# A change to a kernel

A Trainium2 kernel in Tile. Each change is traced through the code before it is run; then its result is given, and at the end why.

## The inputs

From the reference program:

~~~python
D_MODEL = 1024
BATCH = 1
SEQ = 1024
DEPTH = 2
GRID_W = 64
CTX_LEN = 256
MIX_WIDTH = D_MODEL
N_MIXERS = 4
GROUP_WIDTH = MIX_WIDTH // N_MIXERS
HEAD_DIM = 64
RWKV_HEADS = GROUP_WIDTH // HEAD_DIM
DECAY_LORA = 64
ICLR_LORA = 64
GATE_LORA = 128
READ_COLS = GATE_LORA + GROUP_WIDTH
STATE_COLS = 2 * GROUP_WIDTH + 2 * DECAY_LORA + 2 * ICLR_LORA
RWKV_COLS = READ_COLS + STATE_COLS
POOL_WINDOWS = (2, 4, 8, 16)
POOL_GROUP_DIM = GROUP_WIDTH // len(POOL_WINDOWS)
FOURIER_GROUPS = 4
FOURIER_GROUP_DIM = GROUP_WIDTH // FOURIER_GROUPS
CONV_WIDTH = 31
N_IN = RWKV_COLS + GROUP_WIDTH + GROUP_WIDTH + 2 * GROUP_WIDTH
D_FF = -(-8 * D_MODEL // (3 * 256)) * 256
RMS_EPS = 1e-6
GN_EPS = 64e-5
LN_EPS = 1e-5
POS_BASE = 10000.0
kernel_name = 'hybrid_rwkv7_pool_fnet_conformer_dit'
~~~

The reference program's inputs, by name, type and shape:

~~~text
x: float32 [1, 1024, 1024]
c: float32 [1, 1024]
ctx: float32 [1, 256, 1024]
c_ctx: float32 [1024]
w_mod: float32 [2, 1024, 6144]
b_mod: float32 [2, 6144]
norm1_g: float32 [2, 1024]
norm2_g: float32 [2, 1024]
w_in: float32 [2, 1024, 2176]
w_out: float32 [2, 1024, 1024]
rwkv_mu_prev: float32 [2, 1152]
rwkv_mu_next: float32 [2, 1152]
rwkv_w0: float32 [2, 2, 256]
rwkv_w2: float32 [2, 2, 64, 256]
rwkv_a0: float32 [2, 2, 256]
rwkv_a2: float32 [2, 2, 64, 256]
rwkv_g2: float32 [2, 128, 256]
rwkv_k_k: float32 [2, 256]
rwkv_k_a: float32 [2, 256]
rwkv_r_k: float32 [2, 4, 64]
rwkv_gn_w: float32 [2, 256]
rwkv_gn_b: float32 [2, 256]
pool_w: float32 [2, 4, 64, 64]
pool_scale: float32 [2, 256]
fourier_w: float32 [2, 256, 256]
conv_dw_w: float32 [2, 31, 256]
conv_dw_b: float32 [2, 256]
conv_ln_g: float32 [2, 256]
conv_ln_b: float32 [2, 256]
conv_pw: float32 [2, 256, 256]
ffn_w_in: float32 [2, 1024, 5632]
ffn_w_out: float32 [2, 2816, 1024]
final_norm_g: float32 [1024]
~~~

## The kernel

This version passes the check below. Parts that the changes do not touch are left out, as marked.

~~~python
import math
from contextlib import contextmanager
import numpy as np
import concourse.bass as bass
from concourse import mybir
F32 = mybir.dt.float32
F32R = mybir.dt.float32r
AF = mybir.ActivationFunctionType
ALU = mybir.AluOpType
PSUM = bass.MemoryType.PSUM
DRAM = bass.MemoryType.DRAM
L = 2
D = 1024
T = 1024
TC = 256
NK = 8
NIN = 17
G = 256
NFF = 22
GRID_W = 64
TBS = [("x", 0, 512), ("x", 512, 512), ("c", 0, 256)]
EC = math.exp(-0.5)
PASS = 1e-3 / 2.4
GAPS = 14
MLAG = 4
CLAG = (4, 1, 2)
SIDE = 0
SOLVE = 4
TAPS = 8
FPRI = 0
CPRI = 0
BPRI = 0
RPRI = 0
POOLSOLVE = 0
PREPG = 8
WRING = 3
F2 = 8
M2 = 4
T2 = 73
OUTACT = 0
POOLLO = 1
SPRI = 1000
PSLOW = 0
OLAG = 4
SIDEP = 2
MODP = 2
MK = 7
FR = 'c2'
FILL = ((2.6, 1.2, 0.9), (2.3, 1.0, 0.9))
LA = 2
NC = 14
SHP = ()
ORD = (1, 0)
EARLY = 0
RB = 1
OFILL = (1.0, 0.3, 0.8, 1.0)
LOP = (0, 2, 4)
SPV = ('11', 'T1', 'T2')
FF2 = ((0, 4), (4, 8), (8, 12), (12, 16), (16, 18), (18, 22))
POOL_W = (2, 4, 8, 16)
CB_GL, CB_R, CB_K, CB_V, CB_W, CB_A, CB_POOL, CB_FOUR, CB_CA, CB_CB = 0, 1, 3, 5, 7, 8, 9, 11, 13, 15
PV = [("n1g", 8), ("n2g", 8), ("bmod", 48), ("mup", 9), ("mun", 9), ("w0", 4), ("a0", 4), ("kk", 2), ("ka", 2),
      ("rk", 2), ("gnw", 2), ("gnb", 2), ("psc", 2), ("dwb", 2), ("lng", 2), ("lnb", 2), ("dww", 62)]
PV_OFF, _o = {}, 0
for _n, _w in PV:
    PV_OFF[_n] = _o
    _o += _w
PV_N = _o
CV = [("ident", 128), ("id64", 64), ("ones", 128), ("blk", 128), ("hs", 512), ("mask", 128), ("c64", 128), ("s64", 128), ("pinv", 2),
      ("pedge", 32), ("eps", 4), ("altcol", 2), ("tinit", 256)]
CV_OFF, _o = {}, 0
for _n, _w in CV:
    CV_OFF[_n] = _o
    _o += _w
CV_N = _o
def tile_hybrid_dit(tc, I, out, dbg=None, nlayers=L):
    nc = tc.nc
    from contextlib import ExitStack
    es = ExitStack()
    with es:
        cpool = es.enter_context(tc.tile_pool(name="cpool", bufs=1))
        big = es.enter_context(tc.tile_pool(name="big", bufs=1))
        pps = es.enter_context(tc.tile_pool(name="pps", bufs=1, space=PSUM))
        dr = es.enter_context(tc.tile_pool(name="dr", bufs=1, space=DRAM))
        K = _Kernel(tc, nc, cpool, big, pps, dr, I, out, dbg)
        K.run(nlayers)
class _Kernel:
    NB = {"t2": T2, "f2": F2, "c2": 10, "cp": 2, "m2": M2, "ps": 2, "pb": 2, "pc": 2, "pf": 2}
    NG = 6
    def __init__(s, tc, nc, cpool, big, pps, dr, I, out, dbg):
        s.tc, s.nc, s.cpool, s.big, s.pps, s.dr, s.I, s.out, s.dbg = tc, nc, cpool, big, pps, dr, I, out, dbg
        s.n = s.ngp = s.ndense = 0
        s.lo_eng = nc.vector
    def nm(s, base):
        s.n += 1
        return f"{base}{s.n}"
    def t2(s, dt=F32, tag="t2"):
        return s.big.tile([128, 512], dt, tag=tag, name=s.nm(tag + "_"), bufs=s.NB[tag])
    def f2(s, dt=F32):
        return s.t2(dt, "f2")
    def g(s):
        return s.big.tile([128, 128], F32, tag="g", name=s.nm("g_"), bufs=s.NG)
    def ps(s, tag="ps"):
        return s.pps.tile([128, 512], F32, tag=tag, name=s.nm(tag + "_"), bufs=s.NB[tag])
    def gps(s):
        s.ngp += 1
        return s.ps(("ps", "pc", "pb")[s.ngp % 3])
    def rows(s, nrow, segs, tag="t2"):
        res = [[None, None, None] for _ in range(nrow)]
        for r in res:
            if "x" in segs:
                r[0], r[1] = s.t2(tag=tag), s.t2(tag=tag)
        if "c" in segs:
            for a in range(0, nrow, 2):
                t = s.t2(tag=tag)
                for b in range(min(2, nrow - a)):
                    res[a + b][2] = t[:, b * 256:(b + 1) * 256]
        return res
    def act_row(s, segs):
        r = [None, None, None]
        for i, (seg, o, n) in enumerate(TBS):
            if seg not in segs:
                continue
            if seg == "x":
                r[i] = (s.t2(F32R), s.t2(F32R))
            else:
                t = s.t2(F32R)
                r[i] = (t[:, 0:256], t[:, 256:512])
        return r
    def mm(s, o, l, r, start, stop):
        s.nc.tensor.matmul(o, l, r, start=start, stop=stop)
    @contextmanager
    def low(s, by=40000):
        s.tc.cur_priority += by
        yield
        s.tc.cur_priority -= by
    def dump(s, name, ap, off=0):
        if s.dbg and name in s.dbg:
            w = ap.shape[-1]
            s.nc.sync.dma_start(s.dbg[name][:, off:off + w], ap)
    def lab(s, x):
        s.label = x
        if s.dbg is not None:
            s.dbg.setdefault("_labs", []).append((s.nc.cur_bb.bb.instructions[-1].name, x))
    def consts(s):
        nc = s.nc
        s.fg = s.cpool.tile([128, 8], F32, name="fg")
        s.cc = s.cpool.tile([128, 8, 2], F32, name="cc")
        nc.sync.dma_start(s.cc, s.I["cc"])
        s.sc = s.cpool.tile([128, 8, 2], F32, name="sc")
        nc.scalar.activation(s.sc, s.cc, AF.Silu)
        s.pv = [s.cpool.tile([128, PV_N], F32, name=f"pv{l}") for l in range(L)]
        cv = s.cpool.tile([128, CV_N], F32, name="cv")
        s.C = {n: cv[:, CV_OFF[n]:CV_OFF[n] + w] for n, w in CV}
        nc.sync.dma_start(cv, s.I["cv"])
        for l in range(L):
            nc.sync.dma_start(s.pv[l], s.I["pv"][l])
        nc.sync.dma_start(s.fg, s.I["fg"])
        s.mod = [s.cpool.tile([128, 2, 48], F32, name=f"mod{l}") for l in range(L)]
        s.dv = []
        for l in range(L):
            d = s.cpool.tile([128, 85], F32, name=f"dv{l}")
            t = s.cpool.tile([128, 9], F32, name=f"dvt{l}")
            nc.vector.tensor_tensor(t, s.P(l, "mup"), s.P(l, "mun"), ALU.add)
            nc.vector.tensor_scalar(d[:, 0:9], t, -1.0, 1.0, ALU.mult, ALU.add)
            nc.vector.tensor_scalar(d[:, 9:11], s.P(l, "ka"), -1.0, 1.0, ALU.mult, ALU.add)
            nc.vector.tensor_scalar(d[:, 11:13], s.P(l, "kk"), -0.5, None, ALU.mult)
            for j, (n, w) in enumerate((("w0", 4), ("a0", 4), ("ka", 2))):
                nc.vector.tensor_scalar(d[:, 13 + 4 * j:13 + 4 * j + w], s.P(l, n), 0.5, None, ALU.mult)
            nc.vector.tensor_scalar(d[:, 23:85], s.P(l, "dww"), 0.5, None, ALU.mult)
            s.dv.append(d)
        s.A = [s.cpool.tile([128, 2, 2, 8], F32, name=f"A{l}") for l in range(L)]
    def P(s, l, n, j=None):
        o = PV_OFF[n]
        w = dict(PV)[n]
        return s.pv[l][:, o:o + w] if j is None else s.pv[l][:, o + j:o + j + 1]
    def mod_tile(s, l, j, half, k, tag):
        w = s.t2(tag=tag if l or j > 1 or k < MK else "m2")
        s.nc.sync.dma_start(w, s.I["wmod"][l, 2 * j + half, k // 2][:, (k % 2) * 512:(k % 2 + 1) * 512])
        return w
    def mod_done(s, l, j, half, pt, nt):
        nc = s.nc
        o = j * 8 + half * 4
        nc.vector.tensor_tensor(
            s.mod[l][:, 0:nt, o:o + 4],
            pt[:, 0:4 * nt].rearrange("p (b t) -> p t b", t=nt),
            s.P(l, "bmod")[:, o:o + 4].unsqueeze(1).broadcast_to([128, nt, 4]), ALU.add)
        if j in (1, 4):
            ni = 0 if j == 1 else 1
            g = s.P(l, "n1g" if ni == 0 else "n2g")
            for t in range(nt):
                nc.vector.scalar_tensor_tensor(s.A[l][:, t, ni, half * 4:half * 4 + 4], s.mod[l][:, t, o:o + 4], 1.0,
                                               g[:, half * 4:half * 4 + 4], ALU.add, ALU.mult)
    def mod_pe(s, l, j, half, tag="m2"):
        nc = s.nc
        s.lab("mod")
        ps = s.ps("pf")
        for k in range(8):
            s.mm(ps[0:2, :], s.sc[:, k, :], s.mod_tile(l, j, half, k, tag), k == 0, k == 7)
            yield 2048 * PASS
        row = s.t2(tag=tag)
        nc.scalar.copy(row[0:2, :], ps[0:2, :])
        yield 0
        pt = s.ps("pf")
        for b in range(4):
            s.mm(pt[:, 2 * b:2 * b + 2], row[0:2, b * 128:(b + 1) * 128], s.C["ident"][0:2, 0:2], True, True)
        s.mod_done(l, j, half, pt, 2)
        yield 2048 * PASS
    def mod_sum(s, l, j, half, dve, lag=0, tag="t2", atag=None):
        nc = s.nc
        nt = 1 if l == L - 1 and j > 1 else 2
        acc = [s.t2(tag=atag or tag) for _ in range(nt)]
        for k in range(8):
            s.lab("mod")
            w = s.mod_tile(l, j, half, k, tag)
            for t in range(nt):
                sc = s.sc[:, k, t:t + 1]
                if dve and k:
                    nc.vector.scalar_tensor_tensor(acc[t], w, sc, acc[t], ALU.mult, ALU.add)
                elif dve:
                    nc.vector.tensor_scalar(acc[t], w, sc, None, ALU.mult)
                elif k:
                    x = s.t2(tag=tag)
                    nc.scalar.activation(x, w, AF.Copy, scale=sc)
                    nc.gpsimd.tensor_tensor(acc[t], acc[t], x, ALU.add)
                else:
                    nc.scalar.activation(acc[t], w, AF.Copy, scale=sc)
            if not dve and PSLOW:
                yield
            yield
        for _ in range(lag):
            yield 1
        s.lab("mod")
        pt = s.ps("pf")
        for b in range(4):
            for t in range(nt):
                s.mm(pt[:, nt * b + t:nt * b + t + 1], acc[t][:, b * 128:(b + 1) * 128], s.C["ones"][:, 0:1], True, True)
        s.mod_done(l, j, half, pt, nt)
    def mod_step(s):
        s.nmod += 1
        if s.nmod % MODP == 0:
            for m in list(s.mods):
                x = next(m, 0)
                if x == 0:
                    s.mods.remove(m)
                elif x is None:
                    break
    def wsplit(s, raw, tag="f2", eng=None):
        hi, lo = [s.t2(F32R, tag)[:, :raw.shape[-1]] for _ in range(2)]
        s.split(raw, hi, lo, eng)
        return hi, lo
    def wload(s, src, lo=0, hi=1024, tag="f2", eng=None, rtag="m2"):
        r = []
        for o in range(lo, hi, 512):
            w = min(512, hi - o)
            raw = s.t2(tag=rtag)[:, :w]
            s.nc.sync.dma_start(raw, src[:, o:o + w])
            hl = s.wsplit(raw, tag, eng)
            r += [tuple(x[:, i * 128:(i + 1) * 128] for x in hl) for i in range(w // 128)]
        return r
    def wload2(s, src, cb, f0):
        raw = s.t2(tag="m2")
        s.nc.sync.dma_start(raw.rearrange("p (c n) -> p c n", c=2),
                            src[cb:cb + 2, :, f0 * 128:f0 * 128 + 256].rearrange("c p n -> p c n"))
        hl = s.wsplit(raw)
        return [[tuple(x[:, (2 * c + i) * 128:(2 * c + i + 1) * 128] for x in hl) for i in range(2)] for c in range(2)]
    def gemm(s, ps, w, acts, n):
        last = len(acts) - 1
        for i, ((wh, wl), (ah, al)) in enumerate(zip(w, acts)):
            s.mm(ps[:, :n], wh, ah, i == 0, False)
            s.mm(ps[:, :n], wh, al, False, False)
            s.mm(ps[:, :n], wl, ah, False, i == last)
    def split(s, src, hi, lo, eng=None):
        s.nc.scalar.copy(hi, src)
        (eng or s.lo_eng).tensor_tensor(lo, src, hi.bitcast(F32), ALU.subtract)
    def rstd_g(s, parts, n, nch, epscol, heads, ptag, tiles):
        nc = s.nc
        w = n // 4
        lhs = s.C["blk"][:, 48:80] if heads else s.C["ones"][:, 0:32]
        if len(parts) > 2:
            ps = s.ps(ptag)
        for j, a in enumerate(parts):
            sq = tiles(j)
            nc.scalar.activation(sq[:, :n], a, AF.Square)
            if len(parts) > 2:
                for g in range(4):
                    s.mm(ps[32 * g:32 * g + 32, :w], lhs, sq[:, g * w:(g + 1) * w], j == 0, j == len(parts) - 1)
            elif j:
                nc.vector.tensor_tensor(acc[:, :n], acc[:, :n], sq[:, :n], ALU.add)
            else:
# ... lines 291 to 305 left out
    def rstd(s, *a):
        g = s.rstd_g(*a)
        while True:
            try:
                next(g)
            except StopIteration as e:
                return e.value
    def norm_r(s, h, tb, tag="ps", sq="t2"):
        return s.rstd([h[k][tb] for k in range(NK)], TBS[tb][2], D, 0, False, tag, lambda j: s.t2(tag=sq))
    def norm_tb(s, l, ni, h, tb, act, r=None):
        if r is None:
            r = s.norm_r(h, tb)
        for _ in s.norm_g(l, ni, h, tb, act, r):
            pass
    def norm_g(s, l, ni, h, tb, act, r):
        nc = s.nc
        t = 0 if TBS[tb][0] == "x" else 1
        shj = 0 if ni == 0 else 3
        for k in range(NK):
            hi, lo = act[k][tb]
            sh = s.mod[l][:, t, shj * 8 + k:shj * 8 + k + 1]
            xn = s.t2(tag="c2")[:, :lo.shape[-1]]
            nc.vector.scalar_tensor_tensor(xn, h[k][tb], s.A[l][:, t, ni, k:k + 1], r, ALU.mult, ALU.mult)
            nc.scalar.activation(hi, xn, AF.Identity, bias=sh)
            nc.vector.scalar_tensor_tensor(lo, xn, sh, hi.bitcast(F32), ALU.add, ALU.subtract)
            yield k
    def shift(s, l, cb, u, o):
        nc = s.nc
        mp, mn, c0 = s.P(l, "mup", cb), s.P(l, "mun", cb), s.dv[l][:, cb:cb + 1]
        for tb, (seg, _, n) in enumerate(TBS):
            if u[tb] is None:
                continue
            nc.scalar.activation(o[tb], u[tb], AF.Identity, scale=c0)
            nc.vector.scalar_tensor_tensor(o[tb][:, 1:n], u[tb][:, 0:n - 1], mp, o[tb][:, 1:n], ALU.mult, ALU.add)
            nc.vector.scalar_tensor_tensor(o[tb][:, 0:n - 1], u[tb][:, 1:n], mn, o[tb][:, 0:n - 1], ALU.mult, ALU.add)
        if u[0] is not None:
            nc.vector.scalar_tensor_tensor(o[1][:, 0:1], u[0][:, 511:512], mp, o[1][:, 0:1], ALU.mult, ALU.add)
            nc.vector.scalar_tensor_tensor(o[0][:, 511:512], u[1][:, 0:1], mn, o[0][:, 511:512], ALU.mult, ALU.add)
    def dense(s, l, cb, acts, segs, tag="pf"):
        w = s.wload(s.I["win"][l, cb])
        s.u = u = s.rows(1, segs)[0]
        for tb in range(3):
            if u[tb] is not None:
                yield from s.dense_tb(w, u, acts, tb, tag)
# ... lines 350 to 362 left out
    def first(s, l):
        F = _Rwkv()
        F.w = [s.wload(s.I["win"][l, cb], tag="t2" if l else "f2", rtag="m2" if l else FR) for cb in (CB_W, CB_A)]
        F.u = [s.rows(1, ("x", "c"))[0] for _ in range(2)]
        return F
    def first_tb(s, F, acts, tb):
        s.lab("first")
        for b in range(2):
            for _ in s.dense_tb(F.w[b], F.u[b], acts, tb, "pf"):
                pass
    def spill(s, rows, dst):
        for tb, (_, o, n) in enumerate(TBS):
            if rows[tb] is not None:
                s.nc.sync.dma_start(dst[:, 512 * tb:512 * tb + n], rows[tb])
    def conv1(s, l, R, acts, segs, tag):
        nc = s.nc
        R.hc = []
        for b in range(2):
# ... lines 381 to 388 left out
            d = s.dr.tile([128, 1280], F32, name=s.nm("hc"))
# ... lines 390 to 392 left out
    def rest(s, l, R, acts, segs):
# ... lines 394 to 399 left out
        for b in range(2):
            s.lab("pool1")
            yield from s.dense(l, CB_POOL + b, acts, segs)
            d = s.dr.tile([128, 1280], F32, name=s.nm("pu"))
# ... lines 404 to 418 left out
    BLOCKS = [("x", 0, 352), ("x", 352, 352), ("x", 704, 320), ("c", 0, 256)]
    def window(s, src, seg, o, m, halo, tag):
        n, base = (1024, 0) if seg == "x" else (256, 1024)
        w = s.t2(tag=tag)
        lo, hi = max(o - halo, 0), min(o + m + halo, n)
        a, b = lo - o + halo, hi - o + halo
        if a:
            s.nc.gpsimd.memset(w[:, 0:a], 0.0)
        if b < m + 2 * halo:
            s.nc.gpsimd.memset(w[:, b:m + 2 * halo], 0.0)
        s.nc.sync.dma_start(w[:, a:b], src[:, base + lo:base + hi])
        return w
    def conv2(s, l, R, segs, swB, ymix):
        nc = s.nc
        while not R.conv1:
            yield
        for seg, o, m in s.BLOCKS:
# ... lines 436 to 486 left out
    def ystore(s, k, o, y, ymix):
        s.nc.sync.dma_start(ymix[k][:, o:o + y.shape[-1]], y)
        s.dump(f"y{k}", y, o)
    def pool(s, l, R, segs, swA, ymix):
        nc = s.nc
        while not R.pool1:
            yield
        for b in range(2):
            for seg, o, m_ in s.BLOCKS:
# ... lines 496 to 499 left out
                W = m_ + 16
# ... lines 501 to 533 left out
    def four1(s, R, b, u, segs):
        nc = s.nc
        for seg in segs:
            H = 512 if seg == "x" else 128
# ... lines 538 to 543 left out
            R.eo[seg, b] = e = s.dr.tile([128, 2 * H], F32, name=s.nm("eo"))
            nc.sync.dma_start(e[:, 0:H], ev)
            nc.sync.dma_start(e[:, H:2 * H], od)
    def four2(s, R, segs, swB, ymix):
# ... lines 548 to 557 left out
        for seg in segs:
            s.lab("four2")
            n = 1024 if seg == "x" else 256
            H = n // 2
# ... lines 562 to 588 left out
            nc.sync.dma_start(altr[0:1, 0:H], s.I["alt" + seg])
            ac = 0 if seg == "x" else 1
            altcol = s.C["altcol"][:, ac:ac + 1]
            ps = s.ps("pf")
            for b in range(2):
                for ti in range(nt):
                    s.mm(ps[:, b:b + 1], z[ti][:, b * 128:(b + 1) * 128], altcol, ti == 0, False)
                s.mm(ps[:, b:b + 1], zm[0:1, b * 128:(b + 1) * 128], altcol[0:1, :], False, True)
                yield 0.2 * nt + 0.2
            pm = zm[:, 256:258]
            nc.scalar.copy(pm, ps[:, 0:2])
            cs = []
            for part in range(2):
                pb = [s.ps("pf"), s.ps("pf")]
                for ti in range(nt):
                    tab = s.t2(tag="m2")
                    nc.sync.dma_start(tab[:, :H], s.I["dft" + seg][ti][:, part * H:(part + 1) * H])
                    for b in range(2):
                        s.mm(pb[b][:, :H], z[ti][:, part * 256 + b * 128:part * 256 + (b + 1) * 128], tab[:, 0:H],
                             ti == 0, part == 1 and ti == nt - 1)
                        yield H * 4 * PASS
                for b in range(2):
                    if part == 0:
                        s.mm(pb[b][:, :H], zm[0:1, b * 128:(b + 1) * 128], altr[0:1, 0:H], False, True)
                        c_ = t_()
                        nc.scalar.copy(c_[:, :H], pb[b][:, :H])
                        cs.append(c_)
                        yield H * 4 * PASS
                        continue
                    if seg == "x":
                        y0, y1 = t_(), t_()
                    else:
                        yt = t_()
                        y0, y1 = yt[:, 0:128], yt[:, 128:256]
                    nc.vector.tensor_tensor(y0[:, 0:H], cs[b][:, :H], pb[b][:, :H], ALU.subtract)
                    nc.vector.tensor_tensor(y1[:, H - 1:0:-1], cs[b][:, 1:H], pb[b][:, 1:H], ALU.add)
                    nc.scalar.copy(y1[:, 0:1], pm[:, b:b + 1])
                    if seg == "x":
                        s.ystore(4 + b, 0, y0, ymix)
                        s.ystore(4 + b, 512, y1, ymix)
                    else:
                        s.ystore(4 + b, 1024, yt[:, 0:256], ymix)
    def shifted(s, l, cb, u, segs):
        o = s.rows(1, segs)[0]
        s.shift(l, cb, u, o)
        return o
    def rwkv1(s, l, R, first, acts, segs, segs_r, swA, ymix, start):
        nc = s.nc
        both = ("x", "c")
        R.l, R.segs_r, R.swA, R.ymix = l, segs_r, swA, ymix
        R.store, R.rings = {}, {}
        R.rows = {n: s.dr.tile([128, 2, 1280], F32, name=s.nm("rw")) for n in ("wa", "k", "kn", "r", "v")}
        R.gl = s.dr.tile([128, 1280], F32, name=s.nm("rw"))
        def weave(g):
            for _ in g:
                for a in list(late):
                    if next(a, 0) == 0:
                        late.remove(a)
                s.mod_step()
                if s.nmod % SIDEP == 0:
                    s.weave.step()
        def pr(cb, segs):
            weave(s.dense(l, cb, acts, segs, "pc"))
            return s.shifted(l, cb, s.u, segs)
        def knorm(b, k):
            for tb, (seg, _, n) in enumerate(TBS):
                s.lab("knorm")
                sq, r = s.t2(), s.t2()
                nc.scalar.activation(sq[:, :n], k[tb], AF.Square, scale=s.P(l, "kk", b))
                w = n // 4
                yield
                yield
                ps = s.ps("pb")
                for g in range(4):
                    s.mm(ps[32 * g:32 * g + 32, :w], s.C["blk"][:, 48:80], sq[:, g * w:(g + 1) * w], True, True)
                nc.scalar.activation(r[:, :w], ps[:, :w], AF.Sqrt)
                nc.vector.tensor_scalar(r[:, :w], r[:, :w], 1e-12, None, ALU.max)
                nc.vector.reciprocal(r[:, :w], r[:, :w])
                yield
                yield
                yield
                ps = s.ps("pb")
                for g in range(4):
                    s.mm(ps[:, g * w:(g + 1) * w], s.C["hs"][:, g * 128:(g + 1) * 128], r[:, :w], True, True)
                nc.vector.scalar_tensor_tensor(sq[:, :n], k[tb], s.dv[l][:, 11 + b:12 + b], ps[:, :n], ALU.mult, ALU.mult)
                nc.sync.dma_start(R.rows["kn"][:, b, 512 * tb:512 * tb + n], sq[:, :n])
        late = []
        s.mods, s.nmod = [] if l else [s.mod_sum(l, j, half, half, 4) for j in range(2, 6) for half in range(2)], 0
        for b, u in enumerate(first.u):
            o = s.shifted(l, (CB_W, CB_A)[b], u, both)
            if b == 0:
                for a in o:
                    nc.scalar.activation(a, a, AF.Tanh)
            s.spill(o, R.rows["wa"][:, b, :])
        start()
        weave(s.conv1(l, R, acts, segs, "pc"))
        for b in range(2):
            s.lab("rwkvproj")
            k = pr(CB_K + b, both)
            s.spill(k, R.rows["k"][:, b, :])
            late.append(knorm(b, k))
        for b in range(2):
            s.spill(pr(CB_R + b, segs_r), R.rows["r"][:, b, :])
        assert not late
        R.smask = s.t2()
        nc.gpsimd.memset(R.smask, 1.0)
        nc.gpsimd.memset(R.smask.rearrange("p (c t) -> p c t", t=64)[:, :, 0:1], 0.0)
    def rwkv2(s, R, fill):
        hss = [("c", i) for i in range(2)] + [("x", i) for i in range(8)]
        N = len(hss)
        F = [s.stage(R, *h) for h in hss]
        W = s.weave
        W.filler = fill
        tx = {}
        for it in range(-3, N):
            while it == -1 and not R.rest2:
                W.fill(1.0)
            if it == -1 and POOLLO:
                s.lo_eng = s.nc.gpsimd
            ch = iter(())
            if it >= 0:
                if it + 1 < N:
                    s.states(R, F[it + 1])
                ch = s.chain(R, F[it], F[it + 1] if it + 1 < N else None)
            for g in range(GAPS):
                if g == 0:
                    if 0 <= it + 1 < N:
                        if it == -1:
                            s.states(R, F[0])
                            for h in range(2):
                                s.nc.gpsimd.memset(F[0].VS[h][64 * h:64 * h + 64, :], 0.0)
                        tb_ = W.start(s.front_b(R, F[it + 1]), -BPRI)
                    if it >= 1 and F[it - 1].rd:
                        W.start(s.finish(R, F[it - 1]), RPRI)
                if g == GAPS // 2 and 0 <= it + 2 < N:
                    F[it + 2].v = s.slices(R, "v", F[it + 2], "v")
                if g == max(PREPG - 8, 0) and it + 3 < N:
                    s.loads(R, F[it + 3])
                if g == PREPG and it + 3 < N:
                    tp = W.start(s.prep(R, F[it + 3]))
                if g == (PREPG + 8) % 16:
                    j = it + 2 + (PREPG < 8)
                    if 0 <= j < N:
                        tx[j] = W.start(s.inner(R, F[j]))
                with s.low(-CPRI):
                    W.next(ch, None)
                W.step()
                W.fill(FILL[R.l][min(max(it + 2, 0), 2)])
            for _ in ch:
                pass
            for t in (tb_ if 0 <= it + 1 < N else None, tx.get(it + 2), tp if it + 3 < N else None):
                W.drain(t)
        s.lo_eng = s.nc.vector
        if F[-1].rd:
            W.start(s.finish(R, F[-1]))
        while W.live:
            W.step()
            W.fill(FILL[R.l][2])
    def rg(s, R, name, depth, tag="t2"):
        ring = R.rings.setdefault(name, [[], 0])
        if len(ring[0]) < depth:
            ring[0].append(s.t2(tag=tag))
        ring[1] += 1
        return ring[0][(ring[1] - 1) % depth]
    def stage(s, R, seg, i):
        F = _Rwkv()
        F.seg, F.i, F.ne = seg, i, (2 if seg == "c" else 8)
        F.e = [i, F.ne - 1 - i]
        F.off = 1024 if seg == "c" else 0
        F.rd = seg in R.segs_r
        return F
    def slices(s, R, name, F, ring):
        v = s.rg(R, ring, 1).rearrange("q (b d t) -> q b d t", b=2, d=2)
        for d in range(2):
            o = F.off + 128 * F.e[d]
            s.nc.sync.dma_start(v[:, :, d, :], R.rows[name][:, :, o:o + 128])
        return v
    def loads(s, R, F):
        F.wa, F.k, F.kn = [s.slices(R, n, F, n) for n in ("wa", "k", "kn")]
        if F.rd:
            F.r = s.slices(R, "r", F, "r")
    @staticmethod
    def nat(v, b, d, rev=True):
        return v[:, b, d, ::-1] if d and rev else v[:, b, d, :]
    def prep(s, R, F):
        nc = s.nc
        l = R.l
        rd, nat = F.rd, s.nat
        dp = lambda t_: t_.rearrange("q (d p t) -> q d p t", d=2, p=2)
        s.lab(f"rprep.{F.seg}{F.i}")
        sg, av = s.rg(R, "sg", 1), s.rg(R, "av", 1)
        for d in range(2):
            s.lab(f"rprep.{F.seg}{F.i}")
            ps = s.ps()
            for j, wt in enumerate((R.swA[0][:, 256:512], R.swA[1][:, 0:256])):
                for p in range(2):
                    o = (2 * j + p) * 128
                    s.mm(ps[:, o:o + 128], wt[64 * d:64 * d + 64, p * 128:(p + 1) * 128], nat(F.wa, j, d)[64 * d:64 * d + 64, :], True, True)
            for j, (dst, bias) in enumerate(((sg, 13), (av, 17))):
                for p in range(2):
                    o, b = (2 * j + p) * 128, bias + 2 * d + p
                    nc.scalar.activation(dp(dst)[:, d, p, :], ps[:, o:o + 128], AF.Tanh, scale=0.5, bias=s.dv[l][:, b:b + 1])
            if d == 0:
                yield
        for dst in (sg, av):
            nc.gpsimd.tensor_scalar(dst, dst, 1.0, 1.0, ALU.mult, ALU.add)
        yield
        s.lab(f"rprep.{F.seg}{F.i}")
        iP, Pt, kd = s.rg(R, "iP", 1), s.rg(R, "Pt", 1), sg
        F.Pt = Pt
        nc.vector.tensor_tensor_scan(iP, R.smask, sg, 0.0, ALU.mult, ALU.add)
        nc.scalar.activation(Pt, iP, AF.Exp, scale=-0.5 * EC)
        nc.scalar.activation(iP, iP, AF.Exp, scale=0.5 * EC)
        F.PC = s.big.tile([128, 8], F32, tag="pcs", name=s.nm("pcs"), bufs=5)
        nc.gpsimd.tensor_scalar(F.PC, Pt.rearrange("q (u t) -> q u t", t=64)[:, :, 63], 1.0, 0.0, ALU.mult, ALU.add)
        for p in range(2):
            nc.scalar.activation(dp(kd)[:, :, p, :], dp(av)[:, :, p, :], AF.Identity, scale=s.dv[l][:, 21 + p:22 + p], bias=s.dv[l][:, 9 + p:10 + p])
        yield
        F.KR = [s.rg(R, f"KR{d}", 4) for d in range(2)]
        F.BK = BK = [s.rg(R, f"BK{d}", 1) for d in range(2)]
        for d in range(2):
            s.lab(f"rprep.{F.seg}{F.i}")
            KRv = F.KR[d].rearrange("q (c p j t) -> q c p j t", c=2, p=2, j=2)
            for p in range(2):
                kn = nat(F.kn, p, d)
                nc.vector.tensor_tensor(dp(kd)[:, d, p, :], dp(kd)[:, d, p, :], nat(F.k, p, d), ALU.mult)
                nc.gpsimd.tensor_tensor(dp(av)[:, d, p, :], dp(av)[:, d, p, :], kn, ALU.mult)
                k2, P2 = [a.rearrange("q (c t) -> q c t", c=2) for a in (kn, dp(Pt)[:, d, p, :])]
                nc.vector.scalar_tensor_tensor(KRv[:, :, p, 0, 1:64], k2[:, :, 1:64], -2.0, P2[:, :, 0:63], ALU.mult, ALU.mult)
                nc.gpsimd.tensor_scalar(KRv[:, :, p, 0, 0:1], k2[:, :, 0:1], -2.0, 0.0, ALU.mult, ALU.add)
                if rd:
                    nc.vector.tensor_tensor(KRv[:, :, p, 1, :], nat(F.r, p, d).rearrange("q (c t) -> q c t", c=2), P2, ALU.mult)
            BKv = BK[d].rearrange("q (c p j t) -> q p c j t", c=2, p=2, j=2)
            cv = lambda t_: t_.rearrange("q (d p c t) -> q d p c t", d=2, p=2, c=2)[:, d]
            for h in range(2):
                rows = slice(64 * h, 64 * h + 64)
# ... lines 825 to 828 left out
        if rd:
# ... lines 830 to 832 left out
            R.store["k", F.seg, F.i] = s.dr.tile([128, 512], F32, name=s.nm("ks"))
# ... lines 834 to 839 left out
    def inner(s, R, F):
        nc = s.nc
        BK = F.BK
        N = 128 if F.rd else 64
        F.W = [[s.rg(R, f"W{h}{d}", WRING) for d in range(2)] for h in range(2)]
        Ad = s.dr.tile([2, 2, 4, 2, 32, 32], F32, name=s.nm("Ad"))
        for d in range(2):
            for h in range(2):
# ... lines 848 to 852 left out
                W = F.W[h][d].rearrange("q (u n) -> q u n", n=128)
# ... lines 854 to 877 left out
        U = s.g()
        def at(t, o, *dims):
            return bass.AP(t.tensor, t.offset + o, [t.ap[0], *dims])
        for a in range(2):
            e, x = (nc.vector, nc.gpsimd)[a], As[a][:, :]
            D = lambda o, *dims: at(x, 16 * a + o, [132, 4], *dims)
# ... lines 884 to 891 left out
        T_ = Tt[:, :]
# ... lines 893 to 910 left out
        Td = s.dr.tile([2, 8, 2, 32, 32], F32, name=s.nm("Td"))
# ... lines 912 to 919 left out
    def states(s, R, F):
        F.VS, F.UV = [[s.rg(R, f"{n}{h}", 2) for h in range(2)] for n in ("VS", "UV")]
# ... lines 922 to 983 left out
    def chain(s, R, F, nxt):
        nc = s.nc
        own = [slice(0, 64), slice(64, 128)]
        PH = [(p, h) for p in range(2) for h in range(2)]
# ... lines 988 to 991 left out
        for c in range(2):
            wu = lambda p: (c * 2 + p) * 128
            G_ = [None, None]
            for step in range(4):
                for d in range(2):
# ... lines 997 to 999 left out
                    VSn, co = (F.VS, ut(0) + 128) if c == 0 else (nxt.VS if nxt else None, d * 256)
                    if (step == 2 and not VSn) or (step == 3 and not F.rd):
                        continue
                    ps = s.ps("pc")
# ... lines 1004 to 1033 left out
    def finish(s, R, F):
# ... lines 1035 to 1039 left out
        if F.i < F.ne // 2:
            R.store["y", F.seg, F.i] = s.dr.tile([128, 512], F32, name=s.nm("yb"))
# ... lines 1042 to 1078 left out
        lab()
        for d in range(2):
            for p in range(2):
                nc.vector.tensor_tensor(dp(ks)[:, d, p, :], dp(ps)[:, d, p, :], v_[:, p, d, :], ALU.mult)
        nc.vector.tensor_tensor(y, y, ks, ALU.add)
        ps = s.ps("pb")
        for d in range(2):
            for p in range(2):
                s.mm(dp(ps)[:, d, p, :], R.swA[0][:, p * 128:(p + 1) * 128], gl[:, d, :], True, True)
        yield
        lab()
        nc.vector.tensor_tensor(y, y, ps, ALU.mult)
        for d in range(2):
            to = F.off + 128 * F.e[d]
            for p in range(2):
                nc.sync.dma_start(R.ymix[p][:, to:to + 128], dp(y)[:, d, p, :])
                s.dump(f"y{p}", dp(y)[:, d, p, :], to)
        if F.seg == "c":
            R.ctx = True
    def run(s, nlayers):
        nc = s.nc
        s.consts()
        h = s.rows(NK, ("x", "c"))
        pos = s.t2()
        nc.sync.dma_start(pos[:, 0:320], s.I["pos"])
        def load(tb, k):
            seg, o, n = TBS[tb]
            nc.sync.dma_start(h[k][tb], s.I["xT"][:, k, 512 * tb:512 * tb + n])
            if seg == "c":
                return
            hv = h[k][tb].rearrange("p (r c) -> p r c", c=GRID_W)
            if k < 4:
                r0 = k * 16 + o // 64
                pe = pos[:, r0:r0 + 8].unsqueeze(2).broadcast_to([128, 8, 64])
            else:
                pe = pos[:, k * 64 - 192:k * 64 - 128].unsqueeze(1).broadcast_to([128, 8, 64])
            nc.vector.tensor_tensor(hv, hv, pe, ALU.add)
        mods = [s.mod_pe(0, 1, 0, "t2"), s.mod_sum(0, 1, 1, True, tag="t2"), s.mod_pe(0, 0, 0, "t2"), s.mod_sum(0, 0, 1, False, tag="t2")]
        for k in range(NK):
            for g in mods:
                next(g)
        for k in range(NK):
            load(0, k)
        s.lab("norm1")
        r = [s.norm_r(h, 0, sq="c2")]
        first = s.first(0)
        for g in mods:
            for _ in g:
                pass
        s.lab("norm1")
        for tb in (1, 2):
            for k in range(NK):
                load(tb, k)
        acts = [s.act_row(("x", "c")) for _ in range(NK)]
        for tb in range(3):
            s.lab("norm1")
            s.norm_tb(0, 0, h, tb, acts, r[tb])
            if not tb:
                r += [s.norm_r(h, tb, "pc", "c2") for tb in (1, 2)]
            s.first_tb(first, acts, tb)
        for l in range(nlayers):
            last = l == L - 1
            segs = ("x",) if last else ("x", "c")
            tbs = [tb for tb in range(3) if TBS[tb][0] in segs]
            swA, swB = [s.t2(), s.t2()], [s.t2(), s.t2()]
            ymix = [s.dr.tile([128, 1280], F32, name=s.nm("ymix")) for k in range(NK)]
            ho = [s.dr.tile([128, 1280], F32, name=s.nm("ho")) for k in range(NK)]
            hd = [s.dr.tile([128, 1280], F32, name=s.nm("hd")) for _ in range(NK)]
            def start(h=h):
                for i in range(2):
                    nc.sync.dma_start(swA[i], s.I["swA"][l][:, i * 512:(i + 1) * 512])
                    nc.sync.dma_start(swB[i], s.I["swB"][l][:, i * 512:(i + 1) * 512])
                for tb in tbs:
                    for k in range(NK):
                        n = TBS[tb][2]
                        nc.sync.dma_start(hd[k][:, 512 * tb:512 * tb + n], h[k][tb])
            hid = [s.dr.tile([128, 1280], F32, name=s.nm("hid")) for _ in range(NFF)]
            h2, acts2 = [[None] * 3 for _ in range(NK)], [[None] * 3 for _ in range(NK)]
            if True:
                s.lab("rwkvproj")
                R = _Rwkv()
                R.conv1 = R.pool1 = R.rest2 = R.sided = R.ctx = False
                def fill():
                    for x in s.rest(l, R, acts, segs):
                        s.mod_step()
                        yield x
                    assert not s.mods
                    R.rest2 = True
                    yield from s.four2(R, segs, swB, ymix)
                    while not R.sided or not (last or R.ctx):
                        yield None
                    for tb in tbs[::-1]:
                        yield from s.outp(l, tb, hd, ho, ymix)
                    if not last:
                        yield from norm2c()
                        for f in range(NC):
                            yield from s.ffn1_ctx(l, f, [a[2] for a in acts2], hid[f])
                def norm2c():
                    for _ in range(2):
                        yield
                    s.lab("norm2")
                    hc = s.rows(NK, ("c",))
                    for k in range(NK):
                        h2[k][2] = hc[k][2]
                        nc.sync.dma_start(hc[k][2], ho[k][:, 1024:1280])
                    yield
                    r = yield from s.rstd_g([h2[k][2] for k in range(NK)], 256, D, 0, False, "ps", lambda j: s.t2())
                    for k in range(NK):
                        acts2[k][2] = s.act_row(("c",))[2]
                    for _ in s.norm_g(l, 1, h2, 2, acts2, r):
                        if _ % 2:
                            yield
                def side():
                    yield from s.conv2(l, R, segs, swB, ymix)
                    yield from s.pool(l, R, segs, swA, ymix)
                    while len(s.weave.tails):
                        yield
                    R.sided = True
                s.weave = _Weave(s, None)
                s.weave.start(side(), SIDE)
                s.rwkv1(l, R, first, acts, ("x", "c") if not last else ("x",), segs, swA, ymix, start)
                s.rwkv2(R, fill())
            h, acts = h2, acts2
            ws = []
            s.lab("outproj")
            ya = [None] * 2
            for tb in range(2):
                ya[tb] = []
                for k in range(2):
                    y = s.t2()
                    nc.sync.dma_start(y, ymix[k][:, 512 * tb:512 * tb + 512])
                    ya[tb].append((s.t2(F32R), s.t2(F32R)))
                    s.split(y, *ya[tb][k])
                    s.weave.fill(OFILL[0])
                if not ws:
                    for cb in range(0, NK, 2):
                        ws += s.wload2(s.I["wout"][l], cb, 0)
                        s.weave.fill(OFILL[0])
            wg = s.ffn1_weights(l, not last)
            B = {n: [None] * 4 for n in ("11", "21", "22", "T1", "T2", "T3", "T4")}
            pr = s.ffn1_acts(l, h, B)
            for tb in range(2):
                s.lab("outproj")
                for cb in range(NK):
                    h[cb][tb] = s.t2()
                    nc.sync.dma_start(h[cb][tb], ho[cb][:, 512 * tb:512 * tb + 512])
                    s.resid(l, 2, cb, tb, ws[cb], ya[tb], h)
                    nc.sync.dma_start(ho[cb][:, 512 * tb:512 * tb + 512], h[cb][tb])
                    s.weave.fill(OFILL[1])
                    s.lab("outproj")
                if not tb:
                    for _ in range(ORD[l]):
                        next(pr)
            s.mods = [] if last else [s.mod_sum(l + 1, j, half, True, 0, "m2", "cp") for j in range(6) for half in range(2)]
            s.nmod = 0
            s.ffn1(l, wg, pr, B, [a[2] for a in acts], hid)
            for k in range(NK):
                for tb in tbs:
                    n = TBS[tb][2]
                    if n == 512:
                        h[k][tb] = s.t2()
                    elif k % 2 == 0:
                        t = s.t2()
                        h[k][tb], h[k + 1][tb] = t[:, 0:256], t[:, 256:512]
                    nc.sync.dma_start(h[k][tb], ho[k][:, 512 * tb:512 * tb + n])
            for f0, f1 in FF2:
                s.lab("ffn2")
                hr = [s.act_row(segs) for f in range(f0, f1)]
                for f in range(f0, f1):
                    for tb in tbs:
                        n = TBS[tb][2]
                        x = s.t2(tag="c2")[:, :n]
                        nc.sync.dma_start(x, hid[f][:, 512 * tb:512 * tb + n])
                        s.split(x, *hr[f - f0][tb], nc.gpsimd)
                ws = []
                for cb in range(NK):
                    w = s.t2(tag="m2")[:, :(f1 - f0) * 128]
                    nc.sync.dma_start(w, s.I["ffout"][l][cb, :, f0 * 128:f1 * 128])
                    hl = s.wsplit(w, "f2" if f1 < NFF or cb < 4 else "t2")
                    w = [tuple(x[:, i * 128:(i + 1) * 128] for x in hl) for i in range(f1 - f0)]
                    if f1 < NFF:
# ... lines 1260 to 1263 left out
                    else:
                        ws.append(w)
            while s.mods:
                s.mod_step1()
            order = [2, 0, 1] if not last else tbs
# ... lines 1269 to 1284 left out
    def ffn1_acts(s, l, h, B):
        nc = s.nc
        X = [[None] * 2 for _ in range(NK)]
        def sp(n, k, x):
            B[n][k] = hl = s.t2(F32R), s.t2(F32R)
            nc.scalar.copy(hl[0], x)
            (nc.vector if n in SPV else nc.gpsimd).tensor_tensor(hl[1], x, hl[0].bitcast(F32), ALU.subtract)
        r = []
        for tb in range(2):
            while len(r) <= (1 if RB else tb):
                s.lab("norm2")
                r.append(s.norm_r(h, len(r), "ps", "t2"))
# ... lines 1297 to 1313 left out
        for k in range(4):
            for n, o, a, b in (("T1", X[k][0], X[k][1], X[k][0]), ("T3", X[k][1], X[k + 4][1], X[k][1]),
# ... lines 1316 to 1319 left out
                s.lab("norm2")
        while s.weave.filler is not None:
            s.weave.fill(1e9)
        yield
    def ffn1_weights(s, l, ctx):
        nc = s.nc
        def load(f):
            r = []
            for o, q in ((0, 0), (NFF, 0), (NFF, 1), (0, 1)):
                t = s.t2(tag="c2")
                nc.sync.dma_start(t, s.I["ffin"][l, o + f][:, q * 512:(q + 1) * 512])
                r.append(t)
            return r
        def sp(x):
            hi, lo = s.t2(F32R, "f2"), s.t2(F32R, "f2")
            nc.scalar.copy(hi, x)
            s.nw += 1
            (nc.gpsimd if s.nw % 7 in LOP else nc.vector).tensor_tensor(lo, x, hi.bitcast(F32), ALU.subtract)
            return hi, lo
        s.nw = 0
        nxt = load(0)
        for f in range(NFF):
# ... lines 1342 to 1350 left out
            yield sp(a12)
            if ctx and f >= NC:
                yield sp(a21)
            nc.gpsimd.tensor_tensor(a11, a11, a21, ALU.subtract)
# ... lines 1355 to 1358 left out
    def ffn1(s, l, wg, acts, B, bc, hid):
        nc = s.nc
        q = []
        def take():
            while len(q) <= LA:
                w = next(wg, None)
                if w is None:
                    break
                q.append(w)
            return q.pop(0)
        def prod(w, b):
            ps = s.gps()
            part(ps, w, b, True, True)
            return ps
        def part(ps, w, b, start, stop):
            wh, wl = w
            for k in range(4):
                c = slice(k * 128, (k + 1) * 128)
                s.mm(ps, wh[:, c], b[k][0], start and k == 0, False)
                s.mm(ps, wh[:, c], b[k][1], False, False)
                s.mm(ps, wl[:, c], b[k][0], False, stop and k == 3)
        tt = nc.vector.tensor_tensor
        def have(n):
            while B[n][3] is None:
                next(acts)
        for f in range(NFF):
            s.lab("ffn")
            ctx = bc[0] is not None and f >= NC
            w = take()
            if not f:
# ... lines 1389 to 1460 left out
    def mod_step1(s):
        while s.mods:
            if next(s.mods[0], 0) == 0:
                s.mods.pop(0)
            else:
                break
    def outp(s, l, tb, hi_, ho, ymix):
        nc = s.nc
        seg, _, n = TBS[tb]
        t, ks = (0, range(2, NK)) if seg == "x" else (1, range(NK))
        s.lab("outp")
        acts = []
        for k in ks:
            y = s.t2()[:, :n]
            nc.sync.dma_start(y, ymix[k][:, 512 * tb:512 * tb + n])
            if seg == "c":
                a = s.t2(F32R, "c2")
                a = a[:, 0:256], a[:, 256:512]
            else:
                a = s.t2(F32R, "c2"), s.t2(F32R, "c2" if k < 6 else "cp")
            s.split(y, *a)
            acts.append(a)
            yield 0.1
        for _ in range(OLAG):
            yield None
        for cb in range(NK):
            s.lab("outp")
            w = s.wload(s.I["wout"][l, cb], ks[0] * 128)
            r = s.t2()[:, :n]
            nc.sync.dma_start(r, hi_[cb][:, 512 * tb:512 * tb + n])
            ps = s.ps("pf")
            for i, ((wh, wl), (ah, al)) in enumerate(zip(w, acts)):
                s.mm(ps[:, :n], wh, ah, i == 0, False)
                s.mm(ps[:, :n], wh, al, False, False)
                s.mm(ps[:, :n], wl, ah, False, i == len(acts) - 1)
                if i == len(acts) - 1:
                    gate = s.mod[l][:, t, 16 + cb:17 + cb]
                    if OUTACT:
                        q = s.t2()[:, :n]
                        nc.scalar.activation(q, ps[:, :n], AF.Copy, scale=gate)
                        nc.gpsimd.tensor_tensor(r, q, r, ALU.add)
                    else:
                        nc.vector.scalar_tensor_tensor(r, ps[:, :n], gate, r, ALU.mult, ALU.add)
                    nc.sync.dma_start(ho[cb][:, 512 * tb:512 * tb + n], r)
                if i % 2:
                    yield n * 6 * PASS
    def final(s, h, tb):
        nc = s.nc
        r = s.norm_r(h, tb)
        for k in range(NK):
            y = s.t2()
            nc.vector.scalar_tensor_tensor(y, h[k][tb], s.fg[:, k:k + 1], r, ALU.mult, ALU.mult)
            nc.sync.dma_start(s.out[:, k, 512 * tb:512 * tb + 512], y)
    def resid(s, l, gj, cb, tb, w, acts, h):
        seg, _, n = TBS[tb]
        t = 0 if seg == "x" else 1
        ps = s.gps()
        s.gemm(ps, w, acts, n)
        s.nc.vector.scalar_tensor_tensor(h[cb][tb], ps[:, :n], s.mod[l][:, t, gj * 8 + cb:gj * 8 + cb + 1],
                                         h[cb][tb], ALU.mult, ALU.add)
class _Rwkv:
    pass
class _Weave:
    def __init__(s, k, fill):
        s.k, s.live, s.labs, s.prio, s.tails, s.filler, s.owed = k, [], {}, {}, [], fill, 0.0
    def next(s, g, end):
        s.k.lab(s.labs.get(g, s.k.label))
        with s.k.low(s.prio.get(g, 0)):
            r = next(g, end)
        s.labs[g] = s.k.label
        if r is end and g in s.tails:
            s.tails.remove(g)
        return r
    def start(s, g, prio=0, tail=False):
        s.live.append(g)
        if tail:
            s.tails.append(g)
        s.prio[g] = prio
        return g
    def step(s):
        for g in list(s.live):
            if s.next(g, s) is s:
                s.live.remove(g)
    def drain(s, g):
        while g in s.live:
            if s.next(g, s) is s:
                s.live.remove(g)
    def fill(s, cost):
        s.owed += cost
        while s.filler is not None and s.owed > 0:
            with s.k.low(FPRI):
                c = s.next(s.filler, s)
            if c is s:
                s.filler = None
            elif c is None:
                s.owed = 0.0
                break
            else:
                s.owed -= c
def _chan(a):
    a = np.asarray(a)
    c = a.shape[-1]
    return np.moveaxis(a.reshape(a.shape[:-1] + (c // 128, 128)), -1, 0)
def _const_arrays():
    cv = np.zeros((128, CV_N), np.float32)
    def put(n, a):
        cv[:, CV_OFF[n]:CV_OFF[n] + a.shape[1]] = a
# ... lines 1568 to 1591 left out
    def enc(p):
        a = np.arange(p, dtype=np.float32)[:, None] * om[None, :].astype(np.float32)
        return np.concatenate([np.sin(a), np.cos(a)], axis=-1).astype(np.float32)
# ... lines 1595 to 1616 left out
    for seg, n in (("x", T), ("c", TC)):
        H = n // 2
# ... lines 1619 to 1632 left out
def _pack(i):
    i = {k: np.asarray(v) for k, v in i.items()}
    A = _const_arrays()
# ... lines 1636 to 1638 left out
    def wt(w):
        l, k, c = w.shape
        return w.reshape(l, k // 128, 128, c // 128, 128).transpose(0, 3, 2, 1, 4).reshape(l, c // 128, 128, k)
# ... lines 1642 to 1647 left out
    G_ = lambda n: np.moveaxis(_chan(i[n]), 1, 0)
# ... lines 1649 to 1666 left out
def kernel(**inputs):
# ... lines 1668 to 1672 left out
    for name, a in _pack(inputs).items():
        arrays[f"in_{name}"] = a
        I[name] = nc.dram_tensor(f"in_{name}", a.shape, mybir.dt.from_np(a.dtype), kind="ExternalInput").ap()
    out = nc.dram_tensor("out_0", (128, NK, T), F32, kind="ExternalOutput").ap()
# ... lines 1677 to 1682 left out
~~~

## The check

Each version is built for the chip and then run in the instruction-level simulator with its race detector on. The run must end, and the outputs must be finite and agree with the reference within bounds. A version can fail by a data race, a semaphore race, a deadlock, NaN or inf, wrong values, a read of memory that it has not written, or a refusal by the build. The simulator fills memory that was never written with NaN and refuses most reads of bytes that still belong to an earlier tile. Tile gives a tile its slot at its first write; tiles of one tag take their slots in the order in which the code first writes them, while other ready work may be reordered; a deadlock over slots is found when the kernel is built. The race detector takes semaphore waits and drains, with what follows from them, as order. Queue order serves between TensorE's matmuls and transposes, except in the row-tile case below; on another engine it does not order a compute instruction's write after an earlier compute instruction's read, whatever the distance. It also counts as data races, when nothing orders them, two engines on one PSUM bank and 32-partition quadrant, reads included; two matmuls from different row tiles of one tiling mode into one bank and quadrant; and two Pool instructions in which different Q7 cores both read or both write the same 16 partitions, the cores being counted from each operand's start partition. A wait on an engine's compute instruction covers its earlier compute instructions. Most reads of SBUF or PSUM bytes last written under another tensor's name are refused, padding included.

## Change 1, to the kernel above

~~~diff
--- before.py
+++ after.py
@@ -44,6 +44,10 @@
 OLAG = 4
 SIDEP = 2
 MODP = 2
+MODPE = ((3, 1),)
+MODJ = 6
+MODD = ()
+MODP2 = 2
 MK = 7
 FR = 'c2'
 FILL = ((2.6, 1.2, 0.9), (2.3, 1.0, 0.9))
@@ -673,7 +677,9 @@
                 nc.vector.scalar_tensor_tensor(sq[:, :n], k[tb], s.dv[l][:, 11 + b:12 + b], ps[:, :n], ALU.mult, ALU.mult)
                 nc.sync.dma_start(R.rows["kn"][:, b, 512 * tb:512 * tb + n], sq[:, :n])
         late = []
-        s.mods, s.nmod = [] if l else [s.mod_sum(l, j, half, half, 4) for j in range(2, 6) for half in range(2)], 0
+        s.mods, s.nmod = [] if l else [s.mod_pe(l, j, half, "t2") if (j, half) in MODPE else s.mod_sum(l, j, half, half, 4)
+                                       for j in range(2, MODJ) for half in range(2)], 0
+        s.mods2 = [] if l else [s.mod_sum(l, j, half, (j, half) in MODD, 4) for j in range(MODJ, 6) for half in range(2)]
         for b, u in enumerate(first.u):
             o = s.shifted(l, (CB_W, CB_A)[b], u, both)
             if b == 0:
@@ -734,6 +740,9 @@
                     W.next(ch, None)
                 W.step()
                 W.fill(FILL[R.l][min(max(it + 2, 0), 2)])
+                if it >= -1 and g % MODP2 == 0:
+                    s.nmod = -1
+                    s.mod_step()
             for _ in ch:
                 pass
             for t in (tb_ if 0 <= it + 1 < N else None, tx.get(it + 2), tp if it + 3 < N else None):
@@ -1163,12 +1172,15 @@
                         s.mod_step()
                         yield x
                     assert not s.mods
+                    s.mods = s.mods2
                     R.rest2 = True
                     yield from s.four2(R, segs, swB, ymix)
                     while not R.sided or not (last or R.ctx):
                         yield None
                     for tb in tbs[::-1]:
                         yield from s.outp(l, tb, hd, ho, ymix)
+                    while s.mods:
+                        yield None
                     if not last:
                         yield from norm2c()
                         for f in range(NC):
~~~

### Trace

1. The diff, hunk by hunk.
 - Constants: `MODPE = ((3, 1),)`, `MODJ = 6`, `MODD = ()`, `MODP2 = 2`. No buffers.
 - `rwkv1`: for layer 0, `s.mods` gets `mod_pe(l, 3, 1, "t2")` in place of `mod_sum(l, 3, 1, 1, 4)`. This touches t2 slots, "pf" PSUM and `s.mod[0]`. A new list `s.mods2` covers `range(MODJ, 6)`.
 - `rwkv2`: after `W.fill`, for `it >= -1` and even `g`, `s.nmod = -1` and then `s.mod_step()`.
 - `fill`: `s.mods = s.mods2` after the assertion, and `while s.mods: yield None` after the outp loop.

2. The list built in layer 0. The pairs run (2,0), (2,1), (3,0), (3,1), (4,0), (4,1), (5,0), (5,1). Only (3,1) matches `MODPE`, so seven entries remain `mod_sum` and the fourth is `mod_pe`. `range(6, 6)` is empty, so `s.mods2` is `[]`. Layer 1 gets two empty lists.

3. PSUM for the new generator. `ps = s.ps("pf")` is one whole bank of the two "pf" slots, held over eight steps of `mod_step`. Could this starve another user into a deadlock? The printed projections inside `weave` pass "pc". `rest` calls `dense` with its default "pf", one tile per `tb` as far as the call shows; `dense_tb` is left out. A closing `mod_sum` allocates `pt` and consumes it with no yield in between. `four2` holds two "pf" tiles in `pb`, but starts only after `assert not s.mods`. No printed line needs both slots while `mod_pe` holds one.

4. Operands of `mod_pe`. `s.mm(ps[0:2, :], s.sc[:, k, :], w, k == 0, k == 7)` has a [128, 2] stationary operand and a [128, 512] moving operand, giving a [2, 512] fp32 output in one bank. The first matmul has start. The PSUM page of the Trainium skill says such a matmul clears the bits of the whole 2 KiB bank on the written quadrants; the bank belongs to this tile alone, so no other group loses its sum. `nc.scalar.copy(row[0:2, :], ps[0:2, :])` is a legal PSUM read. These shapes already serve `mod_pe(0, 1, 0, "t2")` in `run`.

5. How the generator is driven. In `run` the `mod_pe` generators get eight `next(g)` calls and then `for _ in g: pass`, which ignores yielded values. In `rwkv1` the driver is `mod_step`: `x = next(m, 0)`, then `if x == 0: s.mods.remove(m)`, `elif x is None: break`. A yielded value therefore carries meaning: 0 says finished, None says stop this round, anything else passes on to the next generator.

6. First trips. (2,0) yields None eight times, so each round breaks there. It then yields 1 four times for `lag`, which lets (2,1) advance, and its next call ends it with the default 0, so it is removed correctly. (3,0) later does the same, and during its lag the round reaches `mod_pe`.

7. Trips through `mod_pe`. Calls 1 to 8 issue the matmuls k = 0..7 and each yields `2048 * PASS`, about 0.853. This is neither 0 nor None, so the round goes on to (4,0), which yields None and breaks. Call 9 allocates `row`, issues the scalar copy and reaches `yield 0`. Is that 0 distinguishable from the end? `next(m, 0)` returns 0 in both cases, so `x == 0` holds and `s.mods.remove(m)` drops the generator at this point.

8. What is lost. The lines after `yield 0` are `pt = s.ps("pf")`, the four matmuls that transpose `row`, and `s.mod_done(l, j, half, pt, 2)`. No call 10 comes, since nothing else keeps the generator. `assert not s.mods` cannot notice, because the list does become empty.

9. Which bytes stay unwritten. `mod_done` would have written `s.mod[l][:, 0:2, o:o + 4]` with o = 3*8 + 4 = 28. So columns 28 to 31 of `mod0`, for both t, lack their writer. Could another entry cover them? (3,0) writes 24..27 and (4,0) writes 32..35, and each (j, half) occurs once. The layer-1 list writes `s.mod[1]`. The tile is allocated once in `cpool` with bufs=1, and no memset of it is printed. Nothing writes these columns.

10. Who reads them. After `outp`, layer 0 is not last, so `norm2c` runs `s.norm_g(l, 1, h2, 2, acts2, r)`. There `shj = 3` and t = 1, so `sh = s.mod[l][:, t, 24 + k]`; at k = 4 this is column 28. `nc.scalar.activation(hi, xn, AF.Identity, bias=sh)` reads that [128, 1] column as its bias, and the next vector instruction reads it as a scalar. Both are reads of bytes never written. The NaN fill would enter `hi` and `lo` for k = 4..7 and from there the ctx FFN, so the read precedes any non-finite output.

11. The remaining places: `while s.mods: yield None`. Could it spin when the list is refilled with layer-1 generators before `ffn1`? The outproj section reads `ho` as written by `outp`, with an `s.weave.fill` per cb through both x blocks, so the filler passes this loop while `s.mods` is still the empty `s.mods2`. The gate opens at once.

12. The `rwkv2` step. At `it == -1` the loop `while ... not R.rest2: W.fill(1.0)` finishes `rest` first, and then `s.mods` is `[]`. `s.nmod` goes -1 to 0, the modulus holds and the loop over an empty list does nothing. `s.nmod` is set to 0 again before `ffn1`. This hunk emits no instruction.

13. Weighing. The one fault is certain on every schedule, since it is fixed while the Python code builds the kernel: `yield 0` is taken as completion, the shift columns 28..31 of layer 0 are never produced, and `norm_g` still reads them. No printed line gives an earlier race, deadlock or space failure. The forecast is a failure at the read of the unwritten bias column, with NaN as its consequence.

Verdict before the run: it reads memory that it has not written, or goes out of bounds (chance of passing: 3 in 100).

### Result

The version read memory that it had not written, or went out of bounds.

~~~text
RuntimeError: Attempt to read data for sbuf tensor mod0_78 (id: 12) accessed memory that's uninitialized
~~~

## Trying a fix

Steps 7 to 10 found this fault. The message's `mod0_78` is `s.mod[0]`, whose columns 28 to 31 lost their writer when `mod_step` took `yield 0` in `mod_pe` for the end. Yielding 1 keeps the generator listed until `mod_done`.

~~~diff
--- before.py
+++ after.py
@@ -205,5 +205,5 @@
         row = s.t2(tag=tag)
         nc.scalar.copy(row[0:2, :], ps[0:2, :])
-        yield 0
+        yield 1
         pt = s.ps("pf")
         for b in range(4):
~~~

The value 1 is neither 0 nor None, so call 10 issues the four matmuls and `mod_done`, and call 11 ends the generator. `run` ignores the value. The new risk is a second "pf" tile and a longer-lived t2 `row` amid interleaved work; both have short consumers. The generator ends before (4,0), so `assert not s.mods` should hold. A hidden slot deadlock remains possible but small. Chance of passing: 92 in 100.

The patched version passed the check.

The run confirms that yielding 1 cures the fault: the build, the race detector and the comparison with the reference all pass (the patched version was not run on a chip). It adds no wait and gives up no part of the change. The pass does not show which line read `mod0` first in the failing run. The comparison with 0 remains in `mod_step`, in `mod_step1` and in the `late` loop of `weave`; a separate end object, as `_Weave.step` uses, would mend all three.

## Why change 1 failed

The deciding rule is the code's own sentinel: `next(m, 0)` gives one value for a generator that has ended and for one that yields 0, so a generator driven by `mod_step` may not yield 0 before its last work is issued. What protected `yield 0` before the change was its driver: only `run` drove `mod_pe`, and its `next(g)` and `for _ in g: pass` ignore the value. A chip would be harmed too (not run): the code shows the shift would be whatever those SBUF bytes held, hence wrong values.

The trace in hindsight. The forecast was right. Step 7 decided it, by asking whether `yield 0` can be told from the default of `next(m, 0)`; steps 8 to 10 followed it to the unwritten columns and a reader. The failing run does not show which reader came first: its message names only the tensor, and `ffn1_acts` is partly left out. Step 3 rested partly on the left-out `rest` and `dense_tb`. Step 11 inferred the filler's progress from the `ho` reads; the failing version reached the simulator, so its build did not spin there. The patched version's pass covers both in the simulator.

To carry over. When a generator is moved to another driver, compare every value it yields with the values that driver treats as end or pause, and check that the lines after each yield still run.
